# A change to a kernel

A Trainium2 kernel in raw Bass. Each change is traced through the code before it is run; then its result is given, and at the end why.

## The inputs

From the reference program:

~~~python
D_MODEL = 1024
BATCH = 1
SEQ = 512
DEPTH = 2
DEC_BATCH = 8
DEC_SEQ = 1
PAST_LEN = 256
PAGE_SIZE = 128
N_PAGES = PAST_LEN // PAGE_SIZE
HEAD_DIM = 64
W_A = D_MODEL // 2
W_B = D_MODEL - W_A
H_A = W_A // HEAD_DIM
H_B = W_B // HEAD_DIM
H_IDX = 4
D_IDX = 64
TOPK_MAX = 256
D_FF = 4 * D_MODEL
ROPE_THETA = 10000.0
EPS = 1e-6
Q_BLOCK = 128
RET_CHUNK = 128
COL_SIZES = (W_A, W_A, W_A, H_IDX * D_IDX, D_IDX, H_IDX, W_B, W_B, W_B, W_B)
N_IN = sum(COL_SIZES)
kernel_name = "hymba_dsa_retention_decoder_step"
F32 = jnp.float32
_drawn_inputs = setup_inputs
def setup_inputs(seed: int = 0) -> dict:
    key = jax.random.key(seed)
    ks = jax.random.split(key, 20)
    used = DEC_BATCH * N_PAGES
    n_pool = used + max(1, used // 4)
    nrm = jax.random.normal
    def gain(k, shape):
        return 1.0 + 0.05 * nrm(k, shape, F32)
    page_table = jax.random.permutation(ks[0], n_pool)[:used].reshape(DEC_BATCH, N_PAGES).astype(jnp.int32)
    return {
        "x_prompt": nrm(ks[1], (BATCH, SEQ, D_MODEL), F32),
        "x_sample": nrm(ks[2], (DEC_BATCH, DEC_SEQ, D_MODEL), F32),
        "cache_k": nrm(ks[3], (DEPTH, n_pool, PAGE_SIZE, H_A, HEAD_DIM), F32),
        "cache_v": nrm(ks[4], (DEPTH, n_pool, PAGE_SIZE, H_A, HEAD_DIM), F32),
        "cache_kidx": nrm(ks[5], (DEPTH, n_pool, PAGE_SIZE, D_IDX), F32),
        "state_ret": nrm(ks[6], (DEPTH, DEC_BATCH, H_B, HEAD_DIM, HEAD_DIM), F32),
        "page_table": page_table,
        "w_in": nrm(ks[7], (DEPTH, D_MODEL, N_IN), F32) * D_MODEL ** -0.5,
        "w_out": nrm(ks[8], (DEPTH, D_MODEL, D_MODEL), F32) * D_MODEL ** -0.5,
        "g_ret": gain(ks[9], (DEPTH, W_B)),
        "g_mix_pre": gain(ks[10], (DEPTH, D_MODEL)),
        "g_mix_post": gain(ks[11], (DEPTH, D_MODEL)),
        "g_ffn_pre": gain(ks[12], (DEPTH, D_MODEL)),
        "g_ffn_post": gain(ks[13], (DEPTH, D_MODEL)),
        "w_up": nrm(ks[14], (DEPTH, D_MODEL, D_FF), F32) * D_MODEL ** -0.5,
        "w_down": nrm(ks[15], (DEPTH, D_FF, D_MODEL), F32) * D_FF ** -0.5,
    }
def setup_inputs(seed=0):
    import zlib
    import numpy as np
    out = dict(_drawn_inputs(seed))
    spreads = {}
    factors = {}
    for name, (base, spread) in spreads.items():
        noise = np.random.default_rng([zlib.crc32(name.encode()), seed]).standard_normal(out[name].shape)
        drawn = base * np.exp(spread * noise) if base else spread * noise
        out[name] = __import__('jax').numpy.asarray(drawn.astype(out[name].dtype))
    for name, factor in factors.items():
        out[name] = (out[name] * factor).astype(out[name].dtype)
    return out
~~~

## The kernel

This version passes the check below. Parts that the changes do not touch are left out, as marked.

~~~python
import numpy as np
import concourse.bass as bass
from concourse import mybir
from contextlib import ExitStack
F32 = mybir.dt.float32
I32 = mybir.dt.int32
ALU = mybir.AluOpType
ACT = mybir.ActivationFunctionType
AX_X = mybir.AxisListType.X
D = 1024
DEPTH = 2
SEQ = 512
NB = 8
PAGE = 128
NPAGES = 2
PAST = PAGE * NPAGES
L = PAST + 1
HD = 64
NH = 8
NI = 4
FF = 4 * D
P = 128
KD = D // P
TOK = SEQ + NB
HALVES = (slice(0, SEQ // 2), slice(SEQ // 2, TOK))
WIDE = TOK - SEQ // 2
NT = SEQ // P
TILES = NT + 1
TOPK_P = min(256, SEQ // 4)
TOPK_S = min(256, L // 4)
W = 512
# ... lines 32 to 34 left out
UNIT = 2048
SLOTS = 4
U_PROJ, U_OUT, U_HALF, U_UP = 16, 4, 4, 8
U_FFN = U_PROJ + U_OUT + U_HALF
UNITS = U_FFN + 4 * U_UP
# ... lines 40 to 46 stand in the diff
CSLOTS = 4
EPS = 1e-6
# ... lines 49 to 62 left out
def parts_of(c):
    return len(BLOCKS) if c in BLOCKED else TILES
def done_base(c):
    return sum(parts_of(m) for m in range(c))
def read_base(c):
    return sum(1 if m in BLOCKED else TILES for m in range(c))
# ... lines 69 to 74 stand in the diff
    if c in BLOCKED:
        return 8 if BLOCKS[i] else 4
# ... lines 77 to 120 left out
BANKS = [dict(X=EARLY_X[q], **{r: EARLY_BANKS[(3 * q + i) % 8] for i, r in enumerate("YWZ")}) for q in range(EARLY)]
# ... lines 122 to 145 left out
def down_ready(q, which):
    p = STAGES[q][2]
    if p < 2:
# ... lines 149 to 158 stand in the diff
    ssc_read=1, sbias_ready=1, smx_ready=2, sp_ready=2, om_ready=2, att_read=32, p_ready=32, gate_ready=5,
    kbd_ready=4, attm_ready=8, sbd_ready=4, qtd_ready=3, o_read=5, gvar_ready=5, b_ready=5, sret_ready=1, sopart=1,
    rstd_ready=6, x_ready=32, hn_ready=16, ht_ready=16, u2_ready=24, u3_ready=24, c22_ready=24, c21_ready=24,
    c12_ready=24, ft_ready=64, c11_dve=4, dn_ready=16, knew_done=8, gain_ready=5, osq_ready=5,
    pads_ready=2, sq_used=54, s_ready=96, kidx_in=256, gains_in=32, state_in=16, out_ki=32, out_k=32, out_v=32,
# ... lines 164 to 179 left out
    def up(sem):
        n[sem.num] = n.get(sem.num, 0) + 1
        return n[sem.num]
    return n, up
def build(nc, x, w_idx, w_all, gains, g_first, g_ret, cache_k, cache_v, cache_ki, state, pages, tab_cos, tab_sin,
# ... lines 185 to 187 left out
    with ctx:
# ... lines 189 to 191 left out
        h_feat = sb("h_feat", [P, KD, TOK])
# ... lines 193 to 196 left out
        arena = sb("arena", [P, BIG + CSLOTS * 4 * L + 3 * W + 256 + 384 + 512])
# ... lines 198 to 210 left out
        zr = [part(TILES * W, n=W) for _ in range(2)]
        v_tok = part(TILES * W, n=W)
        gate = part(TILES * W, n=W)
        qT = part(4 * SEQ, n=SEQ)
        kbd = part(NT * W, n=W)
        mix_flat = mix.rearrange("p j n -> p (j n)")
# ... lines 217 to 226 left out
        top8 = sb("top8", [P, 8])
# ... lines 228 to 237 left out
        gate_flat = gate.rearrange("p t n -> p (t n)")
        mix_high = mix[:, 4:8, :].rearrange("p j n -> p (j n)")
        kbd_flat = kbd.rearrange("p t n -> p (t n)")
        def quarter(a, at):
# ... lines 242 to 248 stand in the diff
        s_tmp = s_sb[0][:, 0:4 * HD].rearrange("p (h d) -> p h d", d=HD)
        neg_mx = sb("neg_mx", [P, 2])
        rsum = sb("rsum", [P, P_SLOTS]); rinv = sb("rinv", [P, 2])
        gn_mu = sb("gn_mu", [P, TILES, NH]); gn_var = sb("gn_var", [P, TILES, NH])
# ... lines 253 to 267 left out
        qs = sb("qs", [P, NB, P]); kTs = sb("kTs", [P, 4, NB])
# ... lines 269 to 271 left out
        last_in1 = quarter(caches, 3072)
# ... lines 273 to 286 left out
        ps = ctx.enter_context(nc.psum_tensor("ps", [P, 8, 512], F32))
        per_layer = {}
        def sem(name):
            s = ctx.enter_context(nc.semaphore(name))
            if name in PER_LAYER:
                per_layer[s.num] = PER_LAYER[name]
            return s
# ... lines 294 to 300 left out
        first_h = sem("first_h")
# ... lines 302 to 311 left out
        stat_mm = sem("stat_mm")
        std_ready = sem("std_ready")
        rstd_ready = sem("rstd_ready")
        tok_mm = sem("tok_mm")
        tok_std = sem("tok_std")
        rtok_ready = sem("rtok_ready")
        h_ready = sem("h_ready")
        proj_done = sem("proj_done")
        proj_read = sem("proj_read")
        proj_p1 = sem("proj_p1")
        proj_c11 = sem("proj_c11")
        proj_p5 = sem("proj_p5")
        proj_u2 = sem("proj_u2")
        proj_u3 = sem("proj_u3")
        proj_c22 = sem("proj_c22")
        proj_c12 = sem("proj_c12")
# ... lines 328 to 334 stand in the diff
        tr_read = sem("tr_read")
        ts_mm = sem("ts_mm")
        ts_read = sem("ts_read")
        dot_mm = sem("dot_mm")
        dot_read = sem("dot_read")
        comb_done = sem("comb_done")
        sdot_mm = sem("sdot_mm")
        srelu_done = sem("srelu_done")
        wx_ready = sem("wx_ready")
        wm_mm = sem("wm_mm")
        wm_ready = sem("wm_ready")
        ssc_mm = sem("ssc_mm")
# ... lines 347 to 350 left out
        cache_used = sem("cache_used")
# ... lines 352 to 369 left out
        sig_ready = sem("sig_ready")
# ... lines 371 to 391 left out
        st_mm = sem("st_mm")
# ... lines 393 to 411 left out
        out_ki = sem("out_ki")
# ... lines 413 to 416 left out
        act_step = sem("act_step")
# ... lines 418 to 431 left out
        now = [0]
# ... lines 433 to 437 left out
        def bank_taken(c, i):
# ... lines 439 to 441 left out
            if n < TILES + 2:
                return proj_read, 2
            return block_read(c, i - 2) if i >= 2 else block_read(c - 1, parts_of(c - 1) + i - 2)
        def chunk_block(c, which):
            a, b = int(which[0]) - 1, int(which[1]) - 1
# ... lines 447 to 453 stand in the diff
        def product_bank(c, n):
            return ps[:, bank_of(c, BLOCKS.index(n)), 0:W].rearrange("p (t n) -> p t n", t=2)
        def product_at(c, n):
            return done_base(c) + BLOCKS.index(n) + 1
        def past(s):
            return now[0] * per_layer.get(s.num, 0)
# ... lines 460 to 581 left out
        def _(pe):
# ... lines 583 to 632 left out
            def project(c, between):
                width = W if c else W_IDX
                for i, t in enumerate(tile_order(c)):
# ... lines 636 to 645 left out
                    for k in range(KD):
# ... lines 647 to 650 left out
                        if t < NT:
# ... lines 652 to 654 left out
                            if half_here:
                                if k == KD - 1:
                                    last.then_inc(proj_done, 1)
# ... lines 658 to 662 left out
                            between(i, k)
# ... lines 664 to 673 stand in the diff
                    if i < 2:
                        unit_here(2 * c + i)
                    taken, value = bank_taken(c, i)
# ... lines 677 to 692 stand in the diff
                        if n == 0:
# ... lines 694 to 702 stand in the diff
                            between(i, k)
                    last.then_inc(proj_done, 1)
                    between(i, KD - 1)
            def transpose_group(z, c0, c1):
                g = counts.get(tr_mm.num, 0) - past(tr_mm)
                if g >= 2:
                    pe.wait_ge(tr_read, past(tr_read) + g - 1)
# ... lines 710 to 713 left out
            def transpose_sample(z, cols):
                for i, (c0, c1) in enumerate(cols):
                    last = nc.tensor.transpose(ps[0:c1 - c0, 7, i * NB:(i + 1) * NB], z[0:NB, NT, c0:c1], idn[0:NB, 0:NB])
                last.then_inc(ts_mm, 1)
            pairs = [(i * P, (i + 1) * P) for i in range(4)]
            heads = [(i * HD, (i + 1) * HD) for i in range(NI + 1)]
            def beside_idx(i, k):
                if now[0]:
                    if (i, k) == (0, 3):
                        last_stats(now[0] - 1)
                    if (i, k) == (1, KD - 1):
                        pe.wait_ge(sq_used, past(sq_used) - PER_LAYER["sq_used"] + square_number(now[0] - 1, 5, 0, KD - 1)[1])
                        token_sums(0)
                    if (i, k) == (2, KD - 1):
# ... lines 728 to 734 stand in the diff
                    pe.wait_ge(rope_done, past(rope_done) + TILES)
# ... lines 736 to 744 stand in the diff
                    else:
                        pe.wait_ge(dot_read, past(dot_read) + j)
                    for e in range(2):
# ... lines 748 to 756 stand in the diff
                    last.then_inc(sdot_mm, 1)
            def beside_k(i, k):
                if (i, k) == (0, 3):
# ... lines 760 to 762 left out
                    last.then_inc(wm_mm, 1)
                if (i, k) == (0, KD - 1):
                    pe.wait_ge(wm_ready, past(wm_ready) + 1)
                    pe.wait_ge(srelu_done, past(srelu_done) + 1)
                    for g in range(2):
                        last = mm(ps[0:NB, 6, P:P + L], wm[:, g, :], rs[:, g, :], start=(g == 0), stop=(g == 1))
                    last.then_inc(ssc_mm, 1)
                if (i, k) == (1, KD - 1):
                    pe.wait_ge(rope_done, past(rope_done) + 2 * TILES)
# ... lines 772 to 778 stand in the diff
                if (i, k) == (2, 1):
                    pe.wait_ge(rope_done, past(rope_done) + 3 * TILES)
                    pe.wait_ge(ts_read, past(ts_read) + 2)
                    transpose_group(zr[0], *pairs[0])
# ... lines 783 to 984 left out
            def product(q, n):
# ... lines 986 to 1012 left out
                last.then_inc(st_mm, 1)
            for l in range(DEPTH):
                now[0] = l
# ... lines 1016 to 1022 stand in the diff
                project_blocks(5, beside_kb)
                project_blocks(6, lambda i, k: beside_heads(6, i, k))
                project(7, beside_vb)
                for n in range(2 * KD):
                    if n == 0:
                        pe.wait_ge(as_read, past(as_read) + 1)
                        pe.wait_ge(bt_read, past(bt_read) + 2)
                        pe.wait_ge(proj_read, past(proj_read) + read_base(CHUNKS))
# ... lines 1031 to 1066 left out
        def _(act):
# ... lines 1068 to 1088 left out
            def square(norm, h, k, src):
# ... lines 1090 to 1096 left out
                else:
                    if added >= 3:
                        act.wait_ge(sq_used, past(sq_used) + added - 2)
                    dst = sqr[added % 2][:, 0:span(h)]
# ... lines 1101 to 1129 left out
            def evacuate(c, i):
                t = NT if c in BLOCKED else tile_order(c)[i]
                r = rows(t)
                if (c, i) in ((0, 0), (0, 2)):
                    act.wait_ge(rtok_ready, past(rtok_ready) + (2 if i else 1))
                act.wait_ge(proj_done, past(proj_done) + done_base(c) + i + 1)
                if c in (3, 7):
                    dst, sc = v_tok[0:r, t, :], 0
# ... lines 1138 to 1146 stand in the diff
                    rr, end = slice(32 * g, 32 * g + r), (W if c else W_IDX - NI)
                    if c1 > end:
                        nc.scalar.activation(wi[0:r, t, :], ps[rr, bank_of(c, i), end - c0:c1 - c0], ACT.Copy,
                                             scale=rtok[rr, 2, t:t + 1]).then_inc(act_step, 1)
                        act.wait_ge(act_step, up(act_step))
                        c1 = end
                    done = proj_read if g == len(pieces) - 1 else act_step
                    nc.scalar.activation(dst[:, c0:c1], ps[rr, bank_of(c, i), 0:c1 - c0], ACT.Copy,
                                         scale=rtok[rr, sc, t:t + 1]).then_inc(done, 1)
                    act.wait_ge(done, up(done))
# ... lines 1157 to 1163 left out
            def take_p1(c):
                if c == 5:
                    act.wait_ge(out_k, past(out_k) + 32)
                act.wait_ge(proj_done, past(proj_done) + product_at(c, 1))
                nc.scalar.activation(quad_of(c, "21"), product_bank(c, 1), ACT.Copy).then_inc(proj_p1, 1)
                act.wait_ge(proj_p1, up(proj_p1))
            def take_p5(c):
                act.wait_ge(proj_done, past(proj_done) + product_at(c, 5))
                nc.scalar.activation(quad_of(c, "22"), product_bank(c, 5), ACT.Copy).then_inc(proj_p5, 1)
                act.wait_ge(proj_p5, up(proj_p5))
# ... lines 1174 to 1181 left out
            def take_first(c):
                act.wait_ge(proj_done, past(proj_done) + product_at(c, 2))
                scaled(c, "11", product_bank(c, 2), proj_c11)
            def scale_quad(c, which, summed):
                act.wait_ge(summed, past(summed) + BLOCKED.index(c) + 1)
                scaled(c, which, quad_of(c, which), proj_scaled)
# ... lines 1188 to 1278 left out
            def take_c11(q):
                m, h = quad(q, "11")
                act.wait_ge(st_mm, past(st_mm) + product_number(q, 2))
                src = ps[:, BANKS[q]["X"], 0:SEQ // 2]
# ... lines 1283 to 1299 left out
            def final_square(q, which):
                m, h = quad(q, which)
                act.wait_ge(dn_ready, past(dn_ready) + down_ready(q, which))
                square(4, h, m, osb[:, m, HALVES[h]])
            for l in range(DEPTH):
                now[0] = l
                if l == 0:
                    token_roots(0)
                    token_roots(1)
                    for i in range(2):
# ... lines 1310 to 1324 stand in the diff
                    if j >= 2:
# ... lines 1326 to 1349 stand in the diff
                evacuate(3, 1)
                take_groups([kT[:, 0, :], kT[:, 1, :]])
                act.wait_ge(ts_mm, past(ts_mm) + 3)
                nc.scalar.activation(kTs[:], ps[:, 7, 0:4 * NB].rearrange("p (h b) -> p h b", b=NB), ACT.Copy).then_inc(ts_read, 1)
                act.wait_ge(ts_read, up(ts_read))
                take_groups([kT[:, 2, :], kT[:, 3, :]])
                act.dma_start(k_out[bass.ds(l, 1)].rearrange("a (t p) n -> p (a t) n", p=P), zr[0][:, 0:NT, :]).then_inc(out_k, 16)
                act.dma_start(ks_out[bass.ds(l, 1)].rearrange("a p n -> (a p) n"), zr[0][0:NB, NT, :]).then_inc(out_k, 16)
# ... lines 1358 to 1540 left out
        def _(dve):
# ... lines 1542 to 1562 left out
            def rope(c, i):
                nh = NH if c else NI + 1
                t, r = i, rows(i)
                if c in BLOCKED:
                    if t < NT:
                        dve.wait_ge(proj_scaled, past(proj_scaled) + 3 * BLOCKED.index(c) + (3 if t < 2 else 2))
                    else:
                        dve.wait_ge(proj_read, past(proj_read) + read_base(c) + 1)
                    z = tokens_of(c)
                    src = z[0:r, t, :]
                else:
                    dve.wait_ge(proj_read, past(proj_read) + read_base(c) + t + 1)
                    z = zr[c % 2]
                    src = raw[(c * TILES + t) % 3][0:r, 0:nh * HD]
                a = src.rearrange("p (h d) -> p h d", d=HD)
                zt = z[0:r, t, 0:nh * HD]
                t2 = rope_tmp[0:r, 0:nh * HD].rearrange("p (h d) -> p h d", d=HD)
                cs = cosT[0:r, t:t + 1, :].to_broadcast([r, nh, HD])
                sn = sinT[0:r, t:t + 1, :].to_broadcast([r, nh, HD])
                v.tensor_tensor(t2[:, :, 0:32], a[:, :, 32:64], sn[:, :, 0:32], ALU.mult).then_inc(dve_step, 1)
                dve.wait_ge(dve_step, up(dve_step))
                v.tensor_tensor(t2[:, :, 32:64], a[:, :, 0:32], sn[:, :, 32:64], ALU.mult).then_inc(dve_step, 1)
                dve.wait_ge(dve_step, up(dve_step))
                v.tensor_tensor(zt.rearrange("p (h d) -> p h d", d=HD), a, cs, ALU.mult).then_inc(dve_step, 1)
                dve.wait_ge(dve_step, up(dve_step))
                v.tensor_tensor(zt, zt, rope_tmp[0:r, 0:nh * HD], ALU.add).then_inc(rope_done, 1)
                dve.wait_ge(rope_done, up(rope_done))
            def chunk_u2(c):
                dve.wait_ge(proj_p1, past(proj_p1) + BLOCKED.index(c) + 1)
                dve.wait_ge(proj_done, past(proj_done) + product_at(c, 6))
                v.tensor_tensor(quad_of(c, "12"), product_bank(c, 6), quad_of(c, "21"), ALU.add).then_inc(proj_u2, 1)
                dve.wait_ge(proj_u2, up(proj_u2))
            def chunk_u3(c):
                dve.wait_ge(proj_done, past(proj_done) + product_at(c, 7))
                v.tensor_tensor(quad_of(c, "21"), product_bank(c, 7), quad_of(c, "21"), ALU.add).then_inc(proj_u3, 1)
                dve.wait_ge(proj_u3, up(proj_u3))
            def chunk_c22(c):
                dve.wait_ge(proj_p5, past(proj_p5) + BLOCKED.index(c) + 1)
                v.tensor_tensor(quad_of(c, "22"), quad_of(c, "22"), quad_of(c, "21"), ALU.add).then_inc(proj_c22, 1)
                dve.wait_ge(proj_c22, up(proj_c22))
            def chunk_c12(c):
                dve.wait_ge(proj_done, past(proj_done) + product_at(c, 3))
                v.tensor_tensor(quad_of(c, "12"), product_bank(c, 3), quad_of(c, "12"), ALU.add).then_inc(proj_c12, 1)
                dve.wait_ge(proj_c12, up(proj_c12))
            def chunk_c21(c):
                dve.wait_ge(proj_done, past(proj_done) + product_at(c, 4))
                v.tensor_tensor(quad_of(c, "21"), quad_of(c, "21"), product_bank(c, 4), ALU.subtract).then_inc(proj_c21, 1)
                dve.wait_ge(proj_c21, up(proj_c21))
            def combine(j):
                b, h = 1 + j // NI, j % NI
                dve.wait_ge(dot_read, past(dot_read) + j + 1)
                r = s_sb[j % 2][:, 0:(b + 1) * P]
                if h == 0:
                    v.tensor_scalar(sc[b], r, wi[:, b, 0:1], None, ALU.mult).then_inc(comb_done, 1)
                    dve.wait_ge(comb_done, up(comb_done))
                else:
                    v.scalar_tensor_tensor(sc[b], r, wi[:, b, h:h + 1], sc[b], ALU.mult, ALU.add).then_inc(comb_done, 1)
                    dve.wait_ge(comb_done, up(comb_done))
                if h == NI - 1:
                    v.tensor_tensor(sc[b][:, b * P:(b + 1) * P], sc[b][:, b * P:(b + 1) * P], causal_bias[:], ALU.add).then_inc(dve_step, 1)
                    dve.wait_ge(dve_step, up(dve_step))
            def select_top(w, t8, rounds):
                for _ in range(rounds):
                    v.max(t8, w).then_inc(dve_step, 1)
                    dve.wait_ge(dve_step, up(dve_step))
                    v.match_replace(w, t8, w, MARK).then_inc(dve_step, 1)
                    dve.wait_ge(dve_step, up(dve_step))
            def block_mask(b):
                v.tensor_scalar(sc[b], sc[b], MARK, NEG, ALU.not_equal, ALU.mult).then_inc(bias_ready, 1)
                dve.wait_ge(bias_ready, up(bias_ready))
# ... lines 1633 to 1819 left out
                v.tensor_tensor(o, o if adds_up(q) else u3s[q % 2], ps[:, BANKS[q]["W"], 0:WIDE], ALU.add).then_inc(c22_ready, 1)
# ... lines 1821 to 1829 left out
                v.tensor_tensor(o, o if adds_up(q) else u2s[q % 2], ps[:, BANKS[q]["W"], 0:WIDE], ALU.add).then_inc(c12_ready, 1)
# ... lines 1831 to 1854 left out
            def ahead(c, i):
                if i == 7:
                    chunk_c12(c)
                if i == 0:
                    chunk_c21(c - 1)
                if i == 4:
                    chunk_u2(c)
# ... lines 1862 to 1883 stand in the diff
                if (c, i, s) == (4, 6, 1):
                    own_values(1)
# ... lines 1886 to 1892 stand in the diff
                if (c, i, s) == (6, 6, 0):
                    decayed_keys(2)
                if (c, i, s) == (6, 6, 1):
                    decayed_keys(3)
# ... lines 1897 to 1903 stand in the diff
                rope(0, 0)
                rope(0, 1)
# ... lines 1906 to 1911 left out
                wv = wi[0:NB, NT:TILES, :]
                v.tensor_tensor(wx[:].rearrange("b g (q h) -> b (g q) h", h=32)[:, :, 0:NI],
# ... lines 1914 to 1926 stand in the diff
                rope(2, 0)
                select_top(sc[1], top8[:], TOPK_P // 8 - 6)
                block_mask(1)
                rope(2, 1)
                dve.wait_ge(ssc_mm, past(ssc_mm) + 1)
# ... lines 1932 to 1936 left out
                rope(2, 2)
                select_top(sc[2], top8[:], 3)
                rope(2, 3)
                select_top(sc[2], top8[:], 3)
# ... lines 1941 to 1947 stand in the diff
                    dve.wait_ge(dve_step, up(dve_step))
                    v.tensor_scalar(nms[:, g:g + 1], mxs[:, g:g + 1], -ATT_SCALE, None, ALU.mult).then_inc(smx_ready, 1)
                    dve.wait_ge(smx_ready, up(smx_ready))
                select_top(sc[3], top8[:], 2)
                for g in range(2):
# ... lines 1953 to 1955 left out
                    v.tensor_scalar(ps_s[:, g, :], ps_s[:, g, :], ris[:, g:g + 1], None, ALU.mult).then_inc(sp_ready, 1)
# ... lines 1957 to 1964 stand in the diff
                rope(4, NT)
# ... lines 1966 to 2073 left out
        def _(pool):
# ... lines 2075 to 2092 left out
            def sum_pair(q, n):
# ... lines 2094 to 2099 left out
                if n == 4 and q >= EARLY:
                    pool.wait_ge(st_mm, past(st_mm) + product_number(q, 2))
                a11, a12, a21, a22 = (block_at(q, which) for which in ("11", "12", "21", "22"))
                s1, s2 = sums_at(q, 1), sums_at(q, 2)
                dst, in0, in1, op = {1: (s1, a21, a22, ALU.add), 2: (s2, s1, a11, ALU.subtract),
                                     3: (a21, a11, a21, ALU.subtract), 4: (a12, a12, s2, ALU.subtract)}[n]
                nc.gpsimd.tensor_tensor(dst, in0, in1, op).then_inc(s_ready, 1)
# ... lines 2107 to 2135 stand in the diff
                    pool.wait_ge(proj_done, past(proj_done) + product_at(c, 0))
# ... lines 2137 to 2144 stand in the diff
            def weight_sums(q):
                sum_pair(q, 1)
# ... lines 2147 to 2150 left out
            for l in range(DEPTH):
                now[0] = l
                pool.wait_ge(ts_read, past(ts_read) + 3)
                for b in range(NB):
                    if b >= CSLOTS:
                        pool.wait_ge(cache_used, past(cache_used) + b - CSLOTS + 1)
                    kc = cring[b % CSLOTS][:].rearrange("p (h k) -> p h k", k=L)
# ... lines 2158 to 2165 stand in the diff
                chunk_sum(4, 3)
                chunk_sum(4, 4)
# ... lines 2168 to 2295 left out
~~~

## The check

Each version is built for the chip and then run in the instruction-level simulator with its race detector on. The run must end, and the outputs must be finite and agree with the reference within bounds. A version can fail by a data race, a semaphore race, a deadlock, NaN or inf, wrong values, a read of memory that it has not written, or a refusal by the build. The simulator fills memory that was never written with NaN and refuses most reads of bytes that still belong to an earlier tile.

## Change 1, to the kernel above

~~~diff
--- before.py
+++ after.py
@@ -40,7 +40,7 @@
 CHUNKS = 8
 CONSTS = 10
 FT = 16
-BLOCKED = (4, 5, 6)
+BLOCKED = (1, 4, 5, 6)
 BLOCKS = (1, 0, 2, 6, 5, 7, 3, 4)
 ATT_STEPS = NT * NH + 4
 P_SLOTS = 4
@@ -69,6 +69,7 @@
 def bank_of(c, i):
     n = done_base(c) + i
     return (0, 1, 2, 3, 5)[n] if n < TILES else n % 2
+DOTS = [(3, 2), (4, 0), (4, 6), (5, 4), (6, 2), (7, 0)]
 ATT_BLOCKS = [(4, 6), (4, 7)] + [(5, i) for i in range(len(BLOCKS))] + [(6, i) for i in range(len(BLOCKS))]
 GATE_ORDER = [NT, 2, 3, 0, 1]
 def block_cost(c, i):
@@ -149,10 +150,10 @@
         return 4 * p + ("11", "22", "21", "12").index(which) + 1
     return 9 + ("11", "21", "22", "12").index(which) // 2 * 4 + {"11": 2 * p - 4, "21": 2 * p - 3, "22": p - 2, "12": p}[which]
 PER_LAYER = dict(
-    proj_done=49, tok_mm=2, tr_mm=19, ts_mm=3, dot_mm=12, sdot_mm=1, wm_mm=1, ssc_mm=1, cache_used=16,
+    proj_done=52, tok_mm=2, tr_mm=19, ts_mm=3, dot_mm=12, sdot_mm=1, wm_mm=1, ssc_mm=1, cache_used=16,
     vrep_mm=1, spt_mm=1, att_mm=32, pt_mm=32, pv_mm=32, as_mm=1, ra_mm=8, su_mm=4, o_mm=4, bt_mm=5, mt_done=16,
-    stat_mm=6, st_mm=168, tok_std=6, proj_read=28, proj_p1=3, proj_c11=3, proj_p5=3, proj_u2=3, proj_u3=3, proj_c22=3, proj_c12=3,
-    proj_c21=3, proj_scaled=9, in_sums=20, chunk_sums=32, gate_sums=4, sig_ready=5, tr_read=19, ts_read=3, dot_read=12, srelu_done=1,
+    stat_mm=6, st_mm=168, tok_std=6, proj_read=24, proj_p1=4, proj_c11=4, proj_p5=4, proj_u2=4, proj_u3=4, proj_c22=4, proj_c12=4,
+    proj_c21=4, proj_scaled=12, first_sums=4, in_sums=12, chunk_sums=32, block_sums=8, sig_ready=5, tr_read=19, ts_read=3, dot_read=12, srelu_done=1,
     wm_ready=1, sp_exp=2, vrep_ready=2, spt_ready=1, p_exp=32, pt_ready=32, as_read=1, blk_read=4,
     gstd_ready=5, bt_read=5, sq_ready=64, wo_read=16, std_ready=6, h_ready=32, p1_ready=24, c11_act=20, f11_ready=16,
     f22_ready=16, f21_ready=16, f12_ready=16, rtok_ready=2, rope_done=25, wx_ready=1, comb_done=12, bias_ready=3,
@@ -242,7 +243,8 @@
             return a[:, at:at + 4 * 2 * P].rearrange("p (k n) -> p k n", n=2 * P)
         in1, in2, in3, in4 = quarter(gate_flat, 3 * W), quarter(mix_high, 0), quarter(mix_high, 2 * W), quarter(temps, 0)
         gate_tmp = [mix_high[:, t * W:(t + 1) * W] for t in range(NT)]
-        cs1, cs2 = quarter(kbd_flat, 0), quarter(kbd_flat, 2 * W)
+        first_in1, first_in4 = quarter(mix_flat, 0), quarter(mix_flat, 2 * W)
+        first_cs, cs = [[quarter(a, 2 * i * W) for i in range(2)] for a in (qT.rearrange("p h n -> p (h n)"), kbd_flat)]
         raw = [temps[:, i * W:(i + 1) * W] for i in range(3)]
         rt = p_sb
         s_bd = sb("s_bd", [P, 4, P])
@@ -328,7 +330,8 @@
         proj_c21 = sem("proj_c21")
         proj_scaled = sem("proj_scaled")
         in_sums = sem("in_sums")
-        gate_sums = sem("gate_sums")
+        block_sums = sem("block_sums")
+        first_sums = sem("first_sums")
         chunk_sums = sem("chunk_sums")
         rope_done = sem("rope_done")
         tr_mm = sem("tr_mm")
@@ -447,7 +450,9 @@
             v = wring[(2 * c + b) % SLOTS][:].rearrange("p (k n) -> p k n", n=W)
             return v[:, :, a * 2 * P:(a + 1) * 2 * P]
         def tokens_of(c):
-            return {4: zr[1], 5: zr[0], 6: gate}[c]
+            return {1: zr[1], 4: zr[1], 5: zr[0], 6: gate}[c]
+        def sums_of_chunk(c):
+            return first_cs if c == 1 else cs
         def quad_of(c, which):
             a, b = int(which[0]) - 1, int(which[1]) - 1
             return tokens_of(c)[:, 2 * b:2 * b + 2, a * 2 * P:(a + 1) * 2 * P]
@@ -664,10 +669,10 @@
                     last.then_inc(proj_done, 1)
                     between(i, KD - 1)
             def sums_here(c, n):
-                if c == 6:
-                    pe.wait_ge(gate_sums, past(gate_sums) + n)
+                if c in (1, 6):
+                    pe.wait_ge(block_sums, past(block_sums) + (4 if c == 6 else 0) + n)
                 else:
-                    pe.wait_ge(chunk_sums, past(chunk_sums) + 4 * (4 * BLOCKED.index(c) + n))
+                    pe.wait_ge(chunk_sums, past(chunk_sums) + 4 * (4 * (c - 4) + n))
             def project_blocks(c, between):
                 q = BLOCKED.index(c)
                 for i, n in enumerate(BLOCKS):
@@ -677,16 +682,20 @@
                     pe.wait_ge(taken, past(taken) + value)
                     if n == 6:
                         sums_here(c, 2)
-                        pe.wait_ge(in_sums, past(in_sums) + 4 * 2)
-                    if n == 5 and c == 6:
-                        pe.wait_ge(in_sums, past(in_sums) + 4 * 5)
+                        pe.wait_ge(first_sums, past(first_sums) + 2)
+                    if n == 5 and c == 1:
+                        pe.wait_ge(first_sums, past(first_sums) + 1)
+                    if n == 5 and c > 1:
+                        pe.wait_ge(in_sums, past(in_sums) + 4 * (3 if c == 6 else 1))
                     if n == 7:
                         sums_here(c, 3)
-                        pe.wait_ge(in_sums, past(in_sums) + 4 * 3)
+                        pe.wait_ge(first_sums, past(first_sums) + 3)
                     if n == 3:
                         sums_here(c, 4)
-                    if n == 4:
-                        pe.wait_ge(in_sums, past(in_sums) + 4 * 4)
+                    if n == 4 and c == 1:
+                        pe.wait_ge(first_sums, past(first_sums) + 4)
+                    if n == 4 and c > 1:
+                        pe.wait_ge(in_sums, past(in_sums) + 4 * 2)
                     for k in range(KD):
                         t, j = divmod(k, 4)
                         low, high = slice(t * P, (t + 1) * P), slice((t + 2) * P, (t + 3) * P)
@@ -694,9 +703,9 @@
                             last = sample_tile(c, i, k)
                         else:
                             a = {1: chunk_block(c, "11"), 2: chunk_block(c, "12"), 3: chunk_block(c, "12"),
-                                 4: chunk_block(c, "22"), 5: cs1, 6: cs2, 7: chunk_block(c, "21")}[n][:, j, :]
-                            b = {1: h_feat[:, j, low], 2: h_feat[:, 4 + j, low], 3: h_feat[:, 4 + j, high], 4: in4[:, j, low],
-                                 5: (last_in1 if c == 6 else in1)[:, j, low], 6: in2[:, j, low], 7: in3[:, j, low]}[n]
+                                 4: chunk_block(c, "22"), 5: sums_of_chunk(c)[0], 6: sums_of_chunk(c)[1], 7: chunk_block(c, "21")}[n][:, j, :]
+                            b = {1: h_feat[:, j, low], 2: h_feat[:, 4 + j, low], 3: h_feat[:, 4 + j, high], 4: (first_in4 if c == 1 else in4)[:, j, low],
+                                 5: {1: first_in1, 6: last_in1}.get(c, in1)[:, j, low], 6: in2[:, j, low], 7: in3[:, j, low]}[n]
                             last = mm(product_bank(c, n)[:, t, :], b, a, start=(opens(n) and k == 0), stop=(j == 3),
                                       skip_group_check=True)
                         if k < KD - 1:
@@ -728,7 +737,7 @@
                         pe.wait_ge(sq_used, past(sq_used) - PER_LAYER["sq_used"] + square_number(now[0] - 1, 5, 1, KD - 1)[1])
                         token_sums(1)
             def beside_q(i, k):
-                if (i, k) == (0, KD - 1):
+                if (i, k) == (2, 3):
                     if now[0] == 0:
                         pe.wait_ge(const_in, 16 * CONSTS)
                         pe.wait_ge(zeroed, 1)
@@ -736,9 +745,10 @@
                     transpose_group(zr[0], 0, P)
                     transpose_group(zr[0], P, 2 * P)
                     transpose_sample(zr[0], heads)
+                if (i, k) == (2, 5):
                     transpose_group(zr[0], 2 * P, 2 * P + HD)
-                if 1 <= i <= 3 and k % 4 == 1:
-                    j = 4 * (i - 1) + k // 2
+                if (i, k) in DOTS:
+                    j = 2 * DOTS.index((i, k))
                     b, h = 1 + j // NI, j % NI
                     if j == 0:
                         pe.wait_ge(tr_read, past(tr_read) + 3)
@@ -748,9 +758,12 @@
                         rr = slice(e * HD, (e + 1) * HD)
                         mm(ps[:, 4 + e, 0:(b + 1) * P], qiT[rr, h // 2, b * P:(b + 1) * P], kdup[rr, 0:b + 1, :],
                            start=True, stop=True).then_inc(dot_mm, 1)
-                if (i, k) == (3, KD - 1):
+                if (i, k) == (6, 5):
+                    pe.wait_ge(rope_done, past(rope_done) + TILES + 1)
+                    pe.wait_ge(ts_read, past(ts_read) + 1)
+                    transpose_sample(zr[1], pairs)
+                if (i, k) == (7, 4):
                     pe.wait_ge(kidx_in, past(kidx_in) + 16 * NB * NPAGES)
-                    pe.wait_ge(ts_read, past(ts_read) + 1)
                     for b in range(NB):
                         last = mm(ps[32 * (b % 4):32 * (b % 4) + 32, 2 + b // 4, 0:L], qis[:, b, :], kit[:, b, :],
                                   start=True, stop=True)
@@ -772,7 +785,6 @@
                     pe.wait_ge(dot_read, past(dot_read) + 3 * NI)
                     transpose_group(zr[1], *pairs[0])
                     transpose_group(zr[1], *pairs[1])
-                    transpose_sample(zr[1], pairs)
                 if (i, k) in ((2, 1), (2, 3)):
                     transpose_group(zr[1], *pairs[2 + k // 2])
             def beside_v(i, k):
@@ -1016,7 +1028,7 @@
                 if l == 0:
                     first_chunk()
                 project(0, beside_idx)
-                project(1, beside_q)
+                project_blocks(1, beside_q)
                 project(2, beside_k)
                 project(3, beside_v)
                 project_blocks(4, beside_qb)
@@ -1138,9 +1150,9 @@
                 elif c in BLOCKED:
                     dst, sc = tokens_of(c)[0:r, t, :], (1 if c == 5 else 0)
                 else:
-                    m = c * TILES + t
+                    m = (TILES if c else 0) + t
                     if m >= 3:
-                        act.wait_ge(rope_done, past(rope_done) + m - 2)
+                        act.wait_ge(rope_done, past(rope_done) + m - 2 + (TILES if m - 3 >= TILES else 0))
                     dst, sc = raw[m % 3][0:r, 0:(W if c else W_IDX - NI)], 0
                 pieces = sample_cols(c) if t == NT else [(0, W if c else W_IDX)]
                 for g, (c0, c1) in enumerate(pieces):
@@ -1310,15 +1322,15 @@
                         evacuate(0, i)
                 for i in range(2, TILES):
                     evacuate(0, i)
-                evacuate(1, 0)
+                take_p1(1)
+                evacuate(1, 1)
                 take_groups([qiT[:, 0, :], qiT[:, 1, :], kdup])
                 act.wait_ge(ts_mm, past(ts_mm) + 1)
                 nc.scalar.activation(qis[:, :, 0:NI], ps[0:HD, 7, 0:NI * NB].rearrange("p (h b) -> p b h", b=NB), ACT.Copy).then_inc(act_step, 1)
                 act.wait_ge(act_step, up(act_step))
                 nc.scalar.activation(kit[:, :, PAST], ps[0:HD, 7, NI * NB:(NI + 1) * NB], ACT.Copy).then_inc(ts_read, 1)
                 act.wait_ge(ts_read, up(ts_read))
-                act.dma_start(ki_out[bass.ds(l, 1)].rearrange("a (t p) n -> p (a t) n", p=P), zr[0][:, 0:NT, NI * HD:(NI + 1) * HD]).then_inc(out_ki, 16)
-                act.dma_start(kis_out[bass.ds(l, 1)].rearrange("a p n -> (a p) n"), zr[0][0:NB, NT, NI * HD:(NI + 1) * HD]).then_inc(out_ki, 16)
+                take_first(1)
                 for j in range(3 * NI):
                     b = 1 + j // NI
                     act.wait_ge(dot_mm, past(dot_mm) + j + 1)
@@ -1326,24 +1338,30 @@
                         act.wait_ge(comb_done, past(comb_done) + j - 1)
                     nc.scalar.activation(s_sb[j % 2][:, 0:(b + 1) * P], ps[:, 4 + j % 2, 0:(b + 1) * P], ACT.Relu).then_inc(dot_read, 1)
                     act.wait_ge(dot_read, up(dot_read))
-                    if j % 4 == 3:
-                        evacuate(1, 1 + j // 4)
+                    if j == 3:
+                        act.dma_start(ki_out[bass.ds(l, 1)].rearrange("a (t p) n -> p (a t) n", p=P), zr[0][:, 0:NT, NI * HD:(NI + 1) * HD]).then_inc(out_ki, 16)
+                        act.dma_start(kis_out[bass.ds(l, 1)].rearrange("a p n -> (a p) n"), zr[0][0:NB, NT, NI * HD:(NI + 1) * HD]).then_inc(out_ki, 16)
+                    if j == 5:
+                        take_p5(1)
+                    if j == 9:
+                        scale_quad(1, "22", proj_c22)
+                act.wait_ge(ts_mm, past(ts_mm) + 2)
+                q_s = ps[:, 7, 0:4 * NB].rearrange("p (h b) -> p b h", b=NB)
+                nc.scalar.activation(qs[0:HD, :, 0:103:34], q_s[0:HD], ACT.Copy).then_inc(act_step, 1)
+                act.wait_ge(act_step, up(act_step))
+                nc.scalar.activation(qs[HD:P, :, 1:104:34], q_s[HD:P], ACT.Copy).then_inc(ts_read, 1)
+                act.wait_ge(ts_read, up(ts_read))
+                scale_quad(1, "12", proj_c12)
                 act.wait_ge(sdot_mm, past(sdot_mm) + 1)
                 nc.scalar.activation(rs[:], ps[:, 2:4, 0:L], ACT.Relu).then_inc(srelu_done, 1)
                 act.wait_ge(srelu_done, up(srelu_done))
-                evacuate(1, 4)
+                scale_quad(1, "21", proj_c21)
                 act.wait_ge(wm_mm, past(wm_mm) + 1)
                 nc.scalar.activation(wm[:], ps[:, 6, 64:64 + 2 * NB].rearrange("p (g b) -> p g b", g=2), ACT.Copy).then_inc(wm_ready, 1)
                 act.wait_ge(wm_ready, up(wm_ready))
                 evacuate(2, 0)
                 evacuate(2, 1)
                 take_groups([qT[:, h, :] for h in range(4)])
-                act.wait_ge(ts_mm, past(ts_mm) + 2)
-                q_s = ps[:, 7, 0:4 * NB].rearrange("p (h b) -> p b h", b=NB)
-                nc.scalar.activation(qs[0:HD, :, 0:103:34], q_s[0:HD], ACT.Copy).then_inc(act_step, 1)
-                act.wait_ge(act_step, up(act_step))
-                nc.scalar.activation(qs[HD:P, :, 1:104:34], q_s[HD:P], ACT.Copy).then_inc(ts_read, 1)
-                act.wait_ge(ts_read, up(ts_read))
                 for i in range(2, TILES):
                     evacuate(2, i)
                 evacuate(3, 0)
@@ -1862,22 +1880,38 @@
                 if c > 4 and i == 6:
                     chunk_u3(c)
                     chunk_c22(c)
-            def weight_sum(n):
+            def weight_sum(c, n):
                 if n == 1:
-                    for u in (12, 13):
+                    for u in (2 * c, 2 * c + 1):
                         dve.wait_ge(w_slot[u % SLOTS], past(w_slot[u % SLOTS]) + 16 * (u // SLOTS + (u % SLOTS >= 2)))
-                    dve.wait_ge(chunk_sums, past(chunk_sums) + 4 * 4 * 2)
-                    dve.wait_ge(proj_done, past(proj_done) + product_at(5, 5))
+                    if c == 6:
+                        dve.wait_ge(chunk_sums, past(chunk_sums) + 4 * 4 * 2)
+                        dve.wait_ge(proj_done, past(proj_done) + product_at(5, 5))
                 if n == 3:
-                    dve.wait_ge(proj_done, past(proj_done) + product_at(6, 0))
+                    dve.wait_ge(proj_done, past(proj_done) + product_at(c, 0))
                 if n == 4:
-                    dve.wait_ge(proj_done, past(proj_done) + product_at(6, 2))
-                a11, a12, a21, a22 = (chunk_block(6, which) for which in ("11", "12", "21", "22"))
-                dst, in0, in1_, op = {1: (cs1, a21, a22, ALU.add), 2: (cs2, cs1, a11, ALU.subtract),
-                                      3: (a21, a11, a21, ALU.subtract), 4: (a12, a12, cs2, ALU.subtract)}[n]
-                v.tensor_tensor(dst, in0, in1_, op).then_inc(gate_sums, 1)
-                dve.wait_ge(gate_sums, up(gate_sums))
-            sums_beside = {(6, 0, 0): 1, (6, 1, 0): 2, (6, 2, 1): 3, (6, 3, 1): 4}
+                    dve.wait_ge(proj_done, past(proj_done) + product_at(c, 2))
+                a11, a12, a21, a22 = (chunk_block(c, which) for which in ("11", "12", "21", "22"))
+                s1, s2 = sums_of_chunk(c)
+                dst, in0, in1_, op = {1: (s1, a21, a22, ALU.add), 2: (s2, s1, a11, ALU.subtract),
+                                      3: (a21, a11, a21, ALU.subtract), 4: (a12, a12, s2, ALU.subtract)}[n]
+                v.tensor_tensor(dst, in0, in1_, op).then_inc(block_sums, 1)
+                dve.wait_ge(block_sums, up(block_sums))
+            def first_sum_of(n):
+                low, high = slice(0, 2 * P), slice(2 * P, SEQ)
+                if n == 1:
+                    if now[0]:
+                        dve.wait_ge(h_ready, past(h_ready))
+                    else:
+                        dve.wait_ge(first_h, KD)
+                b11, b12 = h_feat[:, 0:4, low], h_feat[:, 0:4, high]
+                b21, b22 = h_feat[:, 4:8, low], h_feat[:, 4:8, high]
+                dst, in0, in1_ = {1: (first_in1, b12, b11), 2: (in2, b22, first_in1), 3: (in3, b22, b12),
+                                  4: (first_in4, in2, b21)}[n]
+                v.tensor_tensor(dst, in0, in1_, ALU.subtract).then_inc(first_sums, 1)
+                dve.wait_ge(first_sums, up(first_sums))
+            sums_beside = {(6, 0, 0): (6, 1), (6, 1, 0): (6, 2), (6, 2, 1): (6, 3), (6, 3, 1): (6, 4)}
+            late_rounds = [(4, 7, 0), (4, 7, 1), (5, 1, 0), (5, 6, 1), (5, 7, 0), (5, 7, 1)]
             turns = {(5, 0, 1): (4, 2), (5, 2, 0): (4, 3), (5, 3, 0): (4, 0), (5, 4, 0): (4, 1), (5, 5, 0): (5, NT),
                      (6, 0, 1): (5, 2), (6, 2, 0): (5, 3), (6, 3, 0): (5, 0), (6, 4, 0): (5, 1)}
             def beside(c, i, s):
@@ -1886,7 +1920,11 @@
                 if (c, i, s) in turns:
                     rope(*turns[c, i, s])
                 if (c, i, s) in sums_beside:
-                    weight_sum(sums_beside[c, i, s])
+                    weight_sum(*sums_beside[c, i, s])
+                if (c, i, s) in late_rounds:
+                    select_top(sc[3], top8[:], 1)
+                if (c, i, s) == late_rounds[-1]:
+                    block_mask(3)
                 if (c, i, s) == (6, 5, 0):
                     decayed_keys(0)
                     decayed_keys(1)
@@ -1897,7 +1935,10 @@
             sc = masks
             for l in range(DEPTH):
                 now[0] = l
+                first_sum_of(1)
+                first_sum_of(2)
                 if l == 0:
+                    first_sum_of(3)
                     token_scales(0)
                     token_scales(1)
                     dve.wait_ge(tabs_in, 32)
@@ -1914,13 +1955,38 @@
                                 exps[:].rearrange("b g (q h) -> b (g q) h", h=32)[:, :, 0:NI],
                                 wv.to_broadcast([NB, NB, NI]), ALU.mult).then_inc(wx_ready, 1)
                 dve.wait_ge(wx_ready, up(wx_ready))
+                weight_sum(1, 1)
+                weight_sum(1, 2)
+                if l:
+                    first_sum_of(3)
+                weight_sum(1, 3)
+                weight_sum(1, 4)
+                combine(0)
+                combine(1)
+                chunk_u2(1)
+                combine(2)
+                combine(3)
+                rope(1, NT)
+                combine(4)
+                combine(5)
+                first_sum_of(4)
+                chunk_u3(1)
+                chunk_c22(1)
+                combine(6)
+                combine(7)
+                select_top(sc[1], top8[:], 1)
+                combine(8)
+                combine(9)
+                chunk_c12(1)
+                combine(10)
+                combine(11)
+                select_top(sc[1], top8[:], 1)
+                rope(1, 2)
+                chunk_c21(1)
+                rope(1, 3)
                 rope(1, 0)
-                for j in range(3 * NI):
-                    combine(j)
-                    if j % 4 == 3:
-                        rope(1, 1 + j // 4)
-                rope(1, 4)
-                select_top(sc[1], top8[:], 6)
+                rope(1, 1)
+                select_top(sc[1], top8[:], 4)
                 dve.wait_ge(out_ki, past(out_ki) + 32)
                 dve.wait_ge(tr_mm, past(tr_mm) + 3)
                 dve.wait_ge(ts_mm, past(ts_mm) + 1)
@@ -1941,7 +2007,7 @@
                 rope(2, 4)
                 select_top(sc[2], top8[:], TOPK_P // 8 - 6)
                 block_mask(2)
-                select_top(sc[3], top8[:], 9)
+                select_top(sc[3], top8[:], 3)
                 for g in range(2):
                     dve.wait_ge(cache_used, past(cache_used) + 4 * g + 4)
                     v.reduce_max(mxs[:, g:g + 1], ps[:, 2 + g, 0:L], AX_X).then_inc(dve_step, 1)
@@ -1957,8 +2023,7 @@
                     dve.wait_ge(sp_ready, up(sp_ready))
                 select_top(sc[3], top8[:], 4)
                 chunk_u2(4)
-                select_top(sc[3], top8[:], TOPK_P // 8 - 15)
-                block_mask(3)
+                select_top(sc[3], top8[:], TOPK_P // 8 - 9 - len(late_rounds))
                 own_values(0)
                 chunk_u3(4)
                 chunk_c22(4)
@@ -2107,29 +2172,23 @@
                 pool.wait_ge(s_ready, up(s_ready))
             def input_sum(n):
                 low, high = slice(0, 2 * P), slice(2 * P, SEQ)
-                if n == 1:
-                    if now[0]:
-                        pool.wait_ge(h_ready, past(h_ready))
-                    else:
-                        pool.wait_ge(first_h, KD)
                 if n == 4:
                     pool.wait_ge(rope_done, past(rope_done) + 3 * TILES)
+                    pool.wait_ge(first_sums, past(first_sums) + 2)
                 b11, b12 = h_feat[:, 0:4, low], h_feat[:, 0:4, high]
-                b21, b22 = h_feat[:, 4:8, low], h_feat[:, 4:8, high]
+                b21 = h_feat[:, 4:8, low]
                 if n == 5:
                     pool.wait_ge(cache_used, past(cache_used) + 2 * NB)
-                dst, in0, in1_ = {1: (in1, b12, b11), 2: (in2, b22, in1), 3: (in3, b22, b12), 4: (in4, in2, b21),
-                                  5: (last_in1, b12, b11)}[n]
+                dst, in0, in1_ = {1: (in1, b12, b11), 4: (in4, in2, b21), 5: (last_in1, b12, b11)}[n]
                 for e in range(4):
                     nc.gpsimd.tensor_tensor(dst[:, e], in0[:, e], in1_[:, e], ALU.subtract).then_inc(in_sums, 1)
                     pool.wait_ge(in_sums, up(in_sums))
             def chunk_sum(c, n):
-                q = BLOCKED.index(c)
                 if n == 1:
                     for u in (2 * c, 2 * c + 1):
                         pool.wait_ge(w_slot[u % SLOTS], past(w_slot[u % SLOTS]) + 16 * (u // SLOTS + (u % SLOTS >= 2)))
-                    if q:
-                        pool.wait_ge(proj_done, past(proj_done) + product_at(BLOCKED[q - 1], 5))
+                    if c == 5:
+                        pool.wait_ge(proj_done, past(proj_done) + product_at(4, 5))
                     else:
                         pool.wait_ge(dot_mm, past(dot_mm) + 3 * NI)
                 if n == 3:
@@ -2137,8 +2196,9 @@
                 if n == 4:
                     pool.wait_ge(proj_done, past(proj_done) + product_at(c, 2))
                 a11, a12, a21, a22 = (chunk_block(c, which) for which in ("11", "12", "21", "22"))
-                dst, in0, in1_, op = {1: (cs1, a21, a22, ALU.add), 2: (cs2, cs1, a11, ALU.subtract),
-                                      3: (a21, a11, a21, ALU.subtract), 4: (a12, a12, cs2, ALU.subtract)}[n]
+                s1, s2 = sums_of_chunk(c)
+                dst, in0, in1_, op = {1: (s1, a21, a22, ALU.add), 2: (s2, s1, a11, ALU.subtract),
+                                      3: (a21, a11, a21, ALU.subtract), 4: (a12, a12, s2, ALU.subtract)}[n]
                 for e in range(4):
                     nc.gpsimd.tensor_tensor(dst[:, e], in0[:, e], in1_[:, e], op).then_inc(chunk_sums, 1)
                     pool.wait_ge(chunk_sums, up(chunk_sums))
@@ -2158,8 +2218,6 @@
                     nc.gpsimd.tensor_copy(kc[:, :, PAST], kTs[:, :, b]).then_inc(knew_done, 1)
                     pool.wait_ge(knew_done, up(knew_done))
                 input_sum(1)
-                input_sum(2)
-                input_sum(3)
                 chunk_sum(4, 1)
                 chunk_sum(4, 2)
                 input_sum(4)
~~~

### Trace

1. The hunks, in order.
- `BLOCKED` gains chunk 1; `parts_of`, `done_base`, `read_base` and `BLOCKED.index` shift.
- `DOTS` gives six (i, k) places for the index dot products.
- `PER_LAYER`: proj_done 52, proj_read 24, quad semaphores 4, proj_scaled 12, first_sums 4, in_sums 12, block_sums 8.
- `first_in1`, `first_in4` lie in `mix_flat`, `first_cs` in qT; two semaphores are new or renamed.
- `tokens_of(1)` is `zr[1]`; `sums_of_chunk` is new.
- PE: new waits in `sums_here` and `project_blocks`; `beside_q` is retimed; the second `transpose_sample` (bank 7) moves to (6, 5); the sdot matmuls (banks 2, 3) to (7, 4).
- ACT `evacuate`: raw slot `m = (TILES if c else 0) + t`; the ACT order changes.
- DVE: `weight_sum(c, n)`, `first_sum_of`, `late_rounds`, new order.
- Pool: `input_sum` loses n = 2, 3; `chunk_sum` is reindexed.

2. Counts per layer. proj_done: 5+8+5+5+8+8+8+5 = 52. proj_read: 5+1+5+5+1+1+1+5 = 24. proj_scaled: 3 × 4 = 12. in_sums: n = 1, 4, 5 at 4 each = 12, and PE waits 4 (n = 5, c = 4, 5), 8 (n = 4) and 12 (c = 6), in that call order. block_sums: chunk 1 gives 1..4, chunk 6 gives 5..8, as `(4 if c == 6 else 0) + n` expects. ts_mm order stays heads, q, k. Rounds on `sc[1]`: 1+1+4+10 = 16; on `sc[3]`: 3+2+4+1+6 = 16. All totals agree.

3. Chunk 1 on PE. `done_base(1)` = 5, so blocks i = 0..7 use n = 5..12 and banks 1, 0, 1, 0, 1, 0, 1, 0. Products 1, 0, 2, 6, 5, 7, 3, 4 raise proj_done to 6..13. `bank_taken` for i = 0, 1 returns `proj_read, 2`; `block_read` is not printed. Can PE and DVE block each other? Product 6 needs block_sums ≥ 2 and first_sums ≥ 2, given early. `weight_sum(1, 3)` needs proj_done ≥ 7 and `(1, 4)` needs ≥ 8, both raised before PE reaches the first dots at (3, 2). Dots j = 2 at (4, 0) need dot_read ≥ 2; ACT gives it after comb-free j = 0, 1. Dots j = 4 at (4, 6) need dot_read ≥ 4, so comb_done ≥ 2, then ≥ 2 again for j = 3; `combine(0)`, `combine(1)` precede `chunk_u2(1)`. j = 6 at (5, 4) needs comb_done ≥ 4, reached before `rope(1, NT)`. j = 8 at (6, 2) needs comb_done ≥ 6; j = 10 at (7, 0) needs ≥ 8, after `chunk_c22(1)`, which needs `take_p5(1)` at j = 5 (proj_done ≥ 10). No cycle forms.

4. The moved sample transpose. It waits `rope_done ≥ TILES + 1` = 6, and the sixth rope is now `rope(1, NT)`, which waits proj_read ≥ `read_base(1) + 1` = 6, raised by `evacuate(1, 1)`. `ts_read ≥ 1` frees bank 7's columns. The wait `ts_read + 1` removed from the sdot step is now met earlier on PE at (6, 5), so `qis` and `kit` stay covered. Bank 7 is read by ACT after j = 11, before any later `take_groups`. Closed by `pe.wait_ge(ts_read, past(ts_read) + 1)`.

5. Writer side of `raw`. Chunk 2, t = 0..4 gives m = 5..9 and slots 2, 0, 1, 2, 0. Waits: m = 5 needs rope_done ≥ 3, m = 6 ≥ 4, m = 7 ≥ 5 (chunk 0 ropes of slots 2, 0, 1), m = 8 needs 6 + 5 = 11, m = 9 needs 12. Ropes 6..10 belong to chunk 1, so 11 is `rope(2, 0)` and 12 is `rope(2, 1)`. The writer's waits suit a reader using the same m.

6. Reader side of `raw`. Does `rope` use the same slot? The line `src = raw[(c * TILES + t) % 3][0:r, 0:nh * HD]` is not in the diff. For c = 0 both sides give t % 3. For c = 2 the reader gives (10 + t) % 3 = 1, 2, 0, 1, 2 against the writer's 2, 0, 1, 2, 0. Before the change both sides used `c * TILES + t`. Now `rope(2, t)` reads slot (1 + t) % 3 while tile t lies in slot (2 + t) % 3. The other users agree with this: c = 3, 7 go to `v_tok`, c = 1, 4, 5, 6 to `tokens_of`. The k chunk is rotated from the wrong buffer on every schedule.

7. What the wrong reads meet, with `tile_order(2)` not printed; rope's wait `read_base(c) + t + 1` implies ascending t.
- `rope(2, 0)` waits proj_read ≥ 7 and reads slot 1, columns 0:512. Earlier writers of slot 1 through `evacuate`: chunk 0, t = 1 and t = 4, columns 0:`W_IDX - NI` = 0:320 (five heads of 64). Chunk 1 no longer writes `raw`. Columns 320:512 have no printed writer before this read in layer 0.
- The next writer of slot 1 is `evacuate(2, 2)`, m = 7, which waits only rope_done ≥ 5 and proj_done ≥ 13 + 3 = 16. Nothing orders this ACT write with the three DVE reads in `rope(2, 0)`: DVE waits only proj_read ≥ 7, ACT does not wait for rope 11.
- `rope(2, 1)` reads slot 2 (tile 0's data); `evacuate(2, 3)` writes it after rope_done ≥ 11 only, again unordered with rope 12.

8. Which comes first in time? `raw` is a view of `temps`, whose definition is left out, as is whether a startup step fills it. `rope(2, 0)` sits behind `select_top(sc[1], top8[:], 4)` and the chunk 1 ropes on DVE. `evacuate(2, 2)` sits behind `take_groups` of qT, which needs the transposes at (1, 7), (2, 1), (2, 3), gated by rope_done ≥ 10, and product t = 2 complete. After rope 10 DVE runs four select rounds and then `rope(2, 0)`, provided proj_read ≥ 7 and out_ki ≥ 32, both likely met. ACT needs four transpose groups, four copies and eight matmuls. The two arrive close together; DVE has fewer instructions, so the read probably comes first. If it does, columns 320:512 of slot 1 are unwritten in layer 0, and the first product `a[:, :, 32:64]` over eight heads consumes them. If ACT comes first, the read follows a write it never waited on.

9. Remaining places. `first_cs` in qT is read by products 5 and 6 before ACT writes qT, which follows `evacuate(2, 1)` (proj_done ≥ 15). `first_in4` is written before `chunk_u3(1)`, and PE waits first_sums ≥ 4 at product 4. `in2` for Pool is covered by `first_sums + 2`. DVE writing `first_in1` into `mix` at the start of layer 1 waits h_ready; earlier readers of `mix` are left out. New operands are fp32 SBUF on DVE with at most one PSUM input, which is legal.

10. Weighing. The slot mismatch of step 6 is certain. Wrong k values would only show at the end. The unordered pair on slot 1 exists on every schedule and the detector reports it at the second access. An unwritten read gives NaN that the first DVE product could surface slightly earlier, depending on the unseen state of `temps`. The forecast is a data race on `raw[1]` between `rope(2, 0)` and `evacuate(2, 2)`, with NaN or an unwritten read as the nearer alternative.

Verdict before the run: it fails with a data race (chance of passing: 2 in 100).

### Result

The version read memory that it had not written, or went out of bounds.

~~~text
RuntimeError: Attempt to read data for sbuf tensor arena (id: 13) accessed memory that's partially uninitialized
~~~

## Trying a fix

Step 6 found the slot mismatch, and step 7 its unwritten read. The message names `arena`, from which `raw` is likely cut through `temps`: `rope(2, 0)` reads slot 1 up to column 512, where chunk 0 wrote only 320 columns, while tile 0 lies in slot 2.

~~~diff
--- before.py
+++ after.py
@@ -1592,5 +1592,5 @@
                     dve.wait_ge(proj_read, past(proj_read) + read_base(c) + t + 1)
                     z = zr[c % 2]
-                    src = raw[(c * TILES + t) % 3][0:r, 0:nh * HD]
+                    src = raw[((TILES if c else 0) + t) % 3][0:r, 0:nh * HD]
                 a = src.rearrange("p (h d) -> p h d", d=HD)
                 zt = z[0:r, t, 0:nh * HD]
~~~

Reader and writer now both use slots 2, 0, 1, 2, 0 for chunk 2, and `proj_read` orders each write before its read. The writer's waits for `rope_done` 11 and 12 now cover the true last readers of slots 2 and 0. No count or space changes. The remaining risk is a fault that the stop hid: reuse of `mix`, `qT` or a weight slot in layer 1, guarded in left-out lines, or the later rounds on `sc[3]`. Chance of passing: 77 in 100.

The patched version passed the check.

The run confirms that the one reader line was enough; the patched version was not run on a chip. The patch cures the fault: `rope(2, t)` now reads the slot that holds its tile. It adds no wait and gives up nothing of the change. Mending the writer instead by putting m back to `c * TILES + t` would mean changing its `rope_done` waits too: with m = 10 the new wait would ask for 13, which is `rope(2, 2)` and comes later. The run did not test that, and did not show which read stopped the failing version. The definition of `temps` is left out, so its place in `arena` is inferred; but the patch changes only what `rope` reads, and with it the refused read is gone.

## Why change 1 failed

The message itself gives the deciding rule for a read such as `rope`'s: one that covers bytes never written stops the run, even when other bytes of it were written. Before the change both sides used `c * TILES + t`, so the `proj_read` wait covered the very slot read, and chunk 2 had filled it in full. By the code a chip would be harmed too (not run): k would be rotated from stale bytes and other tiles.

The trace in hindsight. Steps 6 and 7 hold and decide the case. Step 10 then ranked wrongly: "An unwritten read gives NaN that the first DVE product could surface slightly earlier" and forecast the race. This treats the read as one that proceeds and yields NaN, although the check lists a read of unwritten memory as a failure of its own; step 10 names such a read only as an alternative. Step 8 had already judged that the read "probably comes first", and step 10 itself says a race is reported only at the second access, so the read was the likelier first event to fail.

The race with `evacuate(2, 2)` is the same mismatch; the patched version lacks it, since `rope(2, t)` reads the slot its wait covers. Step 3 misstates j = 2: it needs comb_done ≥ 1, and j = 3 needs ≥ 2.

To carry over. When a ring-slot formula is edited on one side, tabulate the other side's slots against it. If the mismatched read comes first and covers columns with no earlier writer, rank the unwritten read above a race that needs a later write.
